# A change to a kernel

A Trainium2 kernel in raw Bass. Each change is traced through the code before it is run; then its result is given, and at the end why.

## The inputs

From the reference program:

~~~python
D_MODEL = 2048
BATCH = 1
SEQ = 256
DEPTH = 1
DEC_BATCH = 8
DEC_SEQ = 4
PAST_LEN = 256
PAGE_SIZE = 128
GDN_HEADS = 8
GDN_DK = 128
GDN_DV = 128
GDN_CONV = 4
GDN_CHUNK = 64
GDN_QK_W = GDN_HEADS * GDN_DK
GDN_V_W = GDN_HEADS * GDN_DV
DSA_HEADS = 8
DSA_KV_HEADS = 2
DSA_HEAD_DIM = 128
IDX_HEADS = 8
IDX_DIM = 64
IDX_SCALE = IDX_HEADS ** -0.5 * IDX_DIM ** -0.5
DSA_TOPK = 256
Q_BLOCK = 128
ROPE_THETA = 500000.0
ROPE_FRACTION = 4
D_FF = 5632
FFN_CONV = 3
NORM_EPS = 1e-6
kernel_name = "hybrid_gdn_dsa_convffn_decode_step"
~~~

The reference program's inputs, by name, type and shape:

~~~text
x_prompt: float32 [1, 256, 2048]
x_sample: float32 [8, 4, 2048]
c_prompt: float32 [1, 2048]
c_sample: float32 [8, 2048]
cache_k: float32 [1, 20, 128, 2, 128]
cache_v: float32 [1, 20, 128, 2, 128]
cache_idx_k: float32 [1, 20, 128, 64]
page_table: int32 [8, 2]
state_gdn: float32 [1, 8, 8, 128, 128]
state_gdn_conv: float32 [1, 8, 3, 3072]
state_ffn_conv: float32 [1, 8, 2, 11264]
w_ada: float32 [1, 2048, 12288]
b_ada: float32 [1, 12288]
g_norm1: float32 [1, 2048]
w_in: float32 [1, 2048, 10328]
w_gdn_conv: float32 [1, 4, 3072]
a_log: float32 [1, 8]
dt_bias: float32 [1, 8]
g_gdn_norm: float32 [1, 128]
w_gdn_out: float32 [1, 1024, 2048]
w_dsa_out: float32 [1, 1024, 2048]
w_o: float32 [1, 2048, 2048]
g_norm2: float32 [1, 2048]
w_up: float32 [1, 2048, 11264]
w_ffn_conv: float32 [1, 3, 11264]
b_ffn_conv: float32 [1, 11264]
w_down: float32 [1, 5632, 2048]
g_final: float32 [2048]
~~~

## The kernel

This version passes the check below. Parts that the changes do not touch are left out, as marked.

~~~python
from contextlib import ExitStack
import numpy as np
import concourse.bass as bass
from concourse import mybir
P = 128
D_MODEL, SEQ, DB, TS = 2048, 256, 8, 4
PAGE, PAST, NPOOL = 128, 256, 20
H, DK, CONV = 8, 128, 4
QH, KV, HD = 8, 2, 128
IH, ID = 8, 64
D_FF, FCONV = 5632, 3
ROPE_THETA, EPS = 500000.0, 1e-6
NS = DB * TS
N = SEQ + NS
NC = 1 + DB
NCP = NC + NC % 2
KT = D_MODEL // P
KS, CT = 4, 2
SLOT = KS * CT * P
RAW, RAW_A = 8, 4
RING, RING_A = 4, 2
QKV_T, Z_T, DSA_T = 3 * H, H, 16
FT = D_FF // P
FC = 4
NCH = FT // FC
LV = 7
# ... lines 27 to 32 left out
V_BADA = 0
V_G1 = V_BADA + 6 * KT
V_G2 = V_G1 + KT
V_GF = V_G2 + KT
# ... lines 37 to 40 left out
V_ALL = V_GN + 1
# ... lines 42 to 51 left out
def constants():
# ... lines 53 to 94 left out
    cs[:NS, PAST:] = np.where(np.arange(TS)[None, :] <= t[:, None], -NEG_TAKEN, NEG_MASK)
    c["causal_s"] = cs
# ... lines 97 to 108 stand in the diff
    ds = bass.ds
    ctx = ExitStack()
    with ctx:
        base0 = ((nc.sbuf_base + 31) // 32) * 32
        class Place:
            def __init__(self, at):
                self.at = at
            def take(self, name, shape, dt=f32):
                size = 4 * int(np.prod(shape[1:]))
                t = nc.alloc_sbuf_tensor_at(name, shape, dt, offset=self.at)
                self.at += (size + 31) // 32 * 32
                return t
        fixed = Place(base0)
        const_at = fixed.at
        consts = fixed.take("consts", [P, sum(CONST_SIZE.values())])
        cv, off = {}, 0
# ... lines 125 to 130 left out
        maskb = cv["maskb"].rearrange("p (b i) -> p b i", b=DB)
        rope = cv["rope"].rearrange("p (m n) -> p m n", m=4)
        rotm = cv["rotm"].rearrange("p (m n) -> p m n", m=2)
        causal = cv["causal"].rearrange("p (c k) -> p c k", c=2)
        causal_s, sel, eps_c, one_c = cv["causal_s"], cv["sel"], cv["eps"], cv["one"]
        vec = fixed.take("vec", [P, V_ALL])
        ada = fixed.take("ada", [P, 6 * KT, NC])
# ... lines 138 to 143 stand in the diff
        rest_a = Place(fixed.at).take("rest_a", [P, RAW_A, KS, CT * P], f32r)
        raw_a = fixed.take("raw_a", [P, RAW_A, KS, CT * P])
        hi_a = fixed.take("hi_a", [P, RING_A, KS, CT * P], f32r)
        ring_at = fixed.at
        hi_b = fixed.take("hi_b", [P, RING - RING_A, KS, CT * P], f32r)
        rest_b = Place(fixed.at).take("rest_b", [P, RAW - RAW_A, KS, CT * P], f32r)
        raw_b = fixed.take("raw_b", [P, RAW - RAW_A, KS, CT * P])
        raw = [raw_a[:, r, :, :] for r in range(RAW_A)] + [raw_b[:, r, :, :] for r in range(RAW - RAW_A)]
        rest = [rest_a[:, r, :, :] for r in range(RAW_A)] + [rest_b[:, r, :, :] for r in range(RAW - RAW_A)]
        w_hi = [hi_a[:, q, :, :] for q in range(RING_A)] + [hi_b[:, q, :, :] for q in range(RING - RING_A)]
# ... lines 154 to 160 left out
        qkv = pl.take("qkv", [P, QKV_T, N])
        z = pl.take("z", [P, Z_T, N])
        dsa_at = pl.at
        dsa = pl.take("dsa", [P, DSA_T, N])
# ... lines 165 to 279 left out
        for q_ in (pl, gq, dt_, mp, fp):
            assert q_.at <= nc.sbuf_usable_end, (q_.at, nc.sbuf_usable_end)
        bank = [ctx.enter_context(nc.psum_tensor(f"bank{i}", [P, 512], f32)) for i in range(8)]
        def sem(name):
            return ctx.enter_context(nc.semaphore(name))
        raw_in = [sem(f"raw_in{i}") for i in range(RAW)]
        raw_free = [sem(f"raw_free{i}") for i in range(RAW)]
# ... lines 287 to 293 stand in the diff
        sq_ready, sq_used, ssq_ready, rs_ready = sem("sq_ready"), sem("sq_used"), sem("ssq_ready"), sem("rs_ready")
        h_t, h_hi_ready, h_lo_ready = sem("h_t"), sem("h_hi_ready"), sem("h_lo_ready")
        conv_y, conv_used = sem("conv_y"), sem("conv_used")
        small_done = sem("small_done")
        row_dve, row_act, row_tr, row_end = sem("row_dve"), sem("row_act"), sem("row_tr"), sem("row_end")
        G = {n: sem("gdn_" + n) for n in (
            "sq ssq rowm bc nrm br qk gram kt e d t1 t1t x xs dt t kss ra rt rs u us kend qkd sa S1 ks rb sb o osq "
            "oss on sin spout ssout dve act").split()}
        X = {n: sem("dsa_" + n) for n in (
            "load rot rotd vt vtd iqm idx rel acc newk topk q rotq s m p pn pt ptm pts o on ot end outd ikn").split()}
        g_sig, mix_done = sem("g_sig"), sem("mix_done")
        x_done = sem("x_done")
        sil_done, act_ready, down_done = sem("sil_done"), sem("act_ready"), sem("down_done")
        y_ready = sem("y_ready")
        used = [0] * 4
        gbase = {}
        for name, groups, sets in (("ada1", 2 * KT // CT, 2), ("qkv", QKV_T // CT, 2), ("z", Z_T // CT, 2),
                                   ("dsa", DSA_T // CT, 2), ("small", 1, 1), ("ada2", 4 * KT // CT, 1),
                                   ("out", 4 * (KT // CT), 4), ("wo", KT // CT, 4),
                                   ("ffn", NCH * (2 * FC // CT + KT // CT), 4)):
# ... lines 314 to 316 left out
        def grp(name, sets, g, i=0, per=0):
            return g % sets, gbase[name][g % sets] + g // sets + i * (per // sets)
        stretches, uses = [], [0] * RAW
        for first, end, size in ((0, BASE["ada2"], RAW), (BASE["ada2"], BASE["out"], RAW_A), (BASE["out"], NSLOTS, RAW)):
            stretches.append((first, end, size, list(uses)))
            for s_ in range(end - first):
                uses[s_ % size] += 1
        def raw_at(name, j, i=0, per=0):
# ... lines 325 to 330 stand in the diff
        LO_DVE = BASE["qkv"] // 2
        block = ctx.enter_context(nc.Block())
        @block.sync
        def _(sp):
            def load(r, use, slot):
                sp.wait_ge(raw_free[r], use + 1)
# ... lines 337 to 358 left out
        def _(pool):
            for r in range(RAW):
                pool.sem_inc(raw_free[r], 1)
            pool.sem_inc(ring_free, RING)
            pool.sem_inc(sq_used, 2)
            pool.sem_inc(h_lo_ready, 2)
            def lo(name, j, i=0, per=0):
                r, _ = raw_at(name, j, i, per)
                q, cnt = split_at(name, j, i, per)
                pool.wait_ge(hi_ready, cnt + 1)
                nc.gpsimd.tensor_tensor(rest[r], raw[r], w_hi[q].bitcast(f32), ALU.subtract).then_inc(lo_ready, 1)
            def h_rest(base):
                with pool.Fori(0, KT // 2) as i:
                    for s_ in range(2):
                        pool.wait_ge(h_hi_ready, i * 2 + base + s_ + 1)
# ... lines 374 to 382 left out
            nc.gpsimd.tensor_tensor(cact[:, :, 1, :], c_f[:, :, :], cact[:, :, 0, :].bitcast(f32), ALU.subtract).then_inc(c_ready, 1)
# ... lines 384 to 395 left out
        def _(act):
            A_ = nc.scalar.activation
            act.sem_inc(conv_used, 2)
            for g_ in range(4):
                act.sem_inc(grp_free[g_], 1)
# ... lines 401 to 403 left out
            act.dma_start(vec[:, :], A["vec"]).then_inc(const_in, 16)
            act.dma_start(heads_v[:, :], A["heads_v"]).then_inc(const_in, 16)
            act.dma_start(ptab[:, :], A["ptab"]).then_inc(X["load"], 16)
            def hi(name, j, i=0, per=0):
                r, use = raw_at(name, j, i, per)
                q, cnt = split_at(name, j, i, per)
                act.wait_ge(raw_in[r], use * 16 + 16)
                act.wait_ge(ring_free, cnt + 1 + (RING - RING_A if name == "ada2" else 0))
                A_(w_hi[q], raw[r], ACT.Copy).then_inc(hi_ready, 1)
# ... lines 413 to 415 left out
            A_(cact[:, :, 0, :], c_f[:, :, :], ACT.Copy).then_inc(c_ready, 1)
            def norm_stats(n):
                with act.Fori(0, KT // 2) as i:
                    for s_ in range(2):
                        if n == 0:
                            for j in range(4):
                                hi("ada1", 4 * s_ + j, i, 8)
                        act.wait_ge(sq_used, i * 2 + n * KT + s_ + 1)
# ... lines 424 to 429 stand in the diff
            def h_round(base):
                with act.Fori(0, KT // 2) as i:
                    for s_ in range(2):
                        act.wait_ge(h_t, i * 2 + base + s_ + 1)
# ... lines 434 to 450 left out
            with act.Fori(0, 5) as i:
# ... lines 452 to 454 left out
                for j in range(4):
                    hi("qkv", LA + 4 + j, i, 8)
                silu_tiles(1, i, 2)
            for j in range(4):
                hi("qkv", 40 + LA + j)
            silu_tiles(10)
            for j in range(4):
# ... lines 462 to 469 stand in the diff
                act.drain()
                act.sem_inc(grp_free[bs], 1)
# ... lines 472 to 475 left out
            with act.Fori(0, 3) as i:
# ... lines 477 to 501 left out
            with act.Fori(0, H) as h:
                A_(sqb[:, 0, :], qkv[:, ds(h, 1), :].rearrange("p k n -> p (k n)"), ACT.Square)
                A_(sqb[:, 1, :], qkv[:, ds(h + H, 1), :].rearrange("p k n -> p (k n)"), ACT.Square).then_inc(G["sq"], 1)
# ... lines 505 to 511 left out
                for m in range(3):
                    last = A_(br[:, m, :], bank[4 + m][:, 0:N], ACT.Copy)
                last.then_inc(G["br"], 1)
# ... lines 515 to 517 left out
                for l in range(1, LV):
                    act.wait_ge(G["x"], h * (LV - 1) + l)
# ... lines 520 to 546 left out
            with ExitStack() as rs_:
                act.wait_ge(X["load"], 16)
                for b in range(DB):
                    for g in range(PAST // PAGE):
# ... lines 551 to 555 left out
                        act.dma_start(v_c[:, b, g, :],
                                      A["cv"][ds(pid, 1), :, :].rearrange("s p n -> (s p) n")).then_inc(X["load"], 16)
            act.wait_ge(X["rotd"], 7)
            act.dma_start(O["k"], dsa[:, QH:QH + KV, :].rearrange("p k n -> p (k n)")).then_inc(out_done, 16)
            act.dma_start(O["v"], dsa[:, QH + KV:QH + 2 * KV, :].rearrange("p k n -> p (k n)")).then_inc(out_done, 16)
# ... lines 561 to 567 left out
            for n in range(3 * IH):
                act.wait_ge(X["idx"], n + 1)
# ... lines 570 to 577 left out
            with act.Fori(0, QH) as h:
# ... lines 579 to 585 left out
                hi("ada2", 8 * H + 2, h, 8)
                hi("ada2", 8 * H + 3, h, 8)
                act.wait_ge(X["pt"], h + 1)
                A_(p_t[:, :, :].rearrange("p c n -> p (c n)"), bank[5][:, 0:3 * P], ACT.Copy).then_inc(X["pts"], 1)
# ... lines 590 to 597 stand in the diff
                last.then_inc(g_sig, 1)
                act.wait_ge(g_sig, (i * 2 + g0) * 2 + which + 1)
                act.sem_inc(grp_free[bs], 1)
# ... lines 601 to 604 left out
            def out_body(i, hold=0):
                for g0 in range(2):
                    for j in range(4):
                        hi("out", LA + 12 * g0 + j, i, 24)
                    gate_tiles(0, i, g0)
                    for j in range(4, 8):
                        hi("out", LA + 12 * g0 + j, i, 24)
                    gate_tiles(1, i, g0)
                    for j in range(8, 12):
# ... lines 614 to 621 stand in the diff
                    hi("wo", LA + j, i, 8)
            for j in range(24 + LA, 32):
                hi("wo", j)
# ... lines 625 to 628 left out
            def ffn_silu(c0, q0, i):
                for c in range(CT):
                    t = i * FC + c0 + c
                    act.wait_ge(conv_y, QKV_T + i * FC + c0 + c + 1)
                    A_(fsil[:, c, :], fy[:, c, :], ACT.Silu,
                       bias=vec[:, ds(t + V_BF, 1)]).then_inc(sil_done, 1)
# ... lines 635 to 655 left out
            act.wait_ge(down_done, NCH * KT)
# ... lines 657 to 660 left out
        def _(dve):
# ... lines 662 to 688 stand in the diff
                g_b = vec[:, gcol:gcol + KT].unsqueeze(2).to_broadcast([P, KT, NC])
                STT(amul[:, :, :], ada[:, (3 * sub + 1) * KT:(3 * sub + 2) * KT, :], 1.0, g_b, ALU.add, ALU.mult)
                dve.drain()
                dve.wait_ge(rs_ready, n + 1)
                with dve.Fori(0, KT // 2) as i:
# ... lines 694 to 705 left out
                    for s_ in range(2):
                        k = i * 2 + s_
                        sh = row(ada[:, ds(k + 3 * sub * KT, 1), :])
                        T_(hf[:, s_, SEQ:].rearrange("p (t b) -> p t b", b=DB), ht[:, s_, SEQ:].rearrange("p (t b) -> p t b", b=DB),
                           sh[:, 1:NC].unsqueeze(1).to_broadcast([P, TS, DB]), ALU.add).then_inc(h_t, 1)
# ... lines 711 to 715 left out
            def conv(psum, c, src, y, st, tile, tap0, taps, hist, ntile, keep):
# ... lines 717 to 719 left out
                for w_ in range(taps):
# ... lines 721 to 723 left out
                    if w_ == 0:
                        S_(y[:, c, 0:SEQ], sp_, wc, None, ALU.mult)
                        S_(y[:, c, SEQ:], ss_, wc, None, ALU.mult)
                        CP(row(keep[:, ds(tile, 1), :]), src[:, c, SEQ:SEQ + taps - 1])
                    else:
                        STT(y[:, c, 0:SEQ], sp_, wc, y[:, c, 0:SEQ], ALU.mult, ALU.add)
                        last = STT(y[:, c, SEQ:], ss_, wc, y[:, c, SEQ:], ALU.mult, ALU.add)
                    if w_ < taps - 1:
                        dve.drain()
# ... lines 733 to 740 stand in the diff
                        conv(bank[2 * bs + c], c, cin, cy, cst, t, V_WC, CONV, HI_S, QKV_T, cpt).then_inc(conv_y, 1)
                    dve.drain()
# ... lines 743 to 756 stand in the diff
            CP(sm_iw[:, :], bank[1][64:64 + H, 0:N])
            dve.drain()
            dve.sem_inc(grp_free[bs], 1)
            dve.sem_inc(small_done, 1)
            dve.wait_ge(row_act, 1)
            STT(sm_t[:, 1, :], sm_t[:, 0, :], 0.0, sm_a[:, :], ALU.max, ALU.add)
# ... lines 763 to 777 left out
            for c in range(2):
                S_(rows[:, 3, c * P:(c + 1) * P], rows[:, 0, c * P:(c + 1) * P], rows[:, 0, (c + 1) * P - 1:(c + 1) * P], None, ALU.subtract)
            T_(rows[:, 3, SEQ:].rearrange("p (t b) -> p t b", b=DB), rows[:, 0, SEQ:].rearrange("p (t b) -> p t b", b=DB),
               rows[:, 0, N - DB:N].unsqueeze(1).to_broadcast([H, TS, DB]), ALU.subtract).then_inc(row_dve, 1)
            dve.wait_ge(row_tr, 1)
            for t_, bk in ((gc_t, 2), (ke_t, 3)):
# ... lines 784 to 793 stand in the diff
                dve.wait_ge(G["nrm"], h + 1)
# ... lines 795 to 797 left out
                for c in range(2):
                    S_(e_p[:, c, :], br[:, 0, c * P:(c + 1) * P], gc_t[:, c, ds(h, 1)], 0.0, ALU.subtract, ALU.min)
# ... lines 800 to 843 left out
                for c in range(2):
                    T_(bt_p[:, :, c, :], at_p[:, c, :].unsqueeze(1).to_broadcast([P, LV - 1, P]), lev[:, 1:LV, :], ALU.mult)
                T_(bt_s[:, :], at_s[:, :], smask[0:NS, 2, :], ALU.mult)
                dve.wait_ge(G["t1t"], h + 1)
                CP(tt[:, 2:4, :].rearrange("p c n -> p (c n)"), bank[3][:, 0:2 * P])
                CP(tt_s[:, 1, :], bank[3][0:NS, 2 * P:2 * P + NS])
                dve.drain()
# ... lines 851 to 857 stand in the diff
                    T_(tv, tv, bank[5][:, 0:w_ * P], ALU.subtract)
                    if l == 1:
# ... lines 860 to 865 stand in the diff
                dve.sem_inc(G["S1"], 1)
                T_(st_out[:, :, :], st_in[:, :, :], br[:, 2, N - DB:N].unsqueeze(2).to_broadcast([P, DB, P]), ALU.mult)
# ... lines 868 to 875 left out
                for m, bk in enumerate((5, 7)):
                    so = st_out[:, 4 * m:4 * m + 4, :].rearrange("p b n -> p (b n)")
                    T_(so, so, bank[bk][:, :], ALU.add)
                dve.wait_ge(G["sb"], h + 1)
                STT(st_p[:, :], st_p[:, :], br[:, 2, SEQ - 1:SEQ], bank[3][:, 0:P], ALU.mult, ALU.add)
                CP(o_b[:, 0:SEQ], bank[2][:, 0:SEQ])
# ... lines 882 to 888 stand in the diff
                T_(o_b[:, :], o_b[:, :], row(z[:, ds(h, 1), :]), ALU.mult)
                dve.drain()
                CP(row(og_hi[:, ds(h, 1), :]), o_b[:, :])
# ... lines 892 to 897 stand in the diff
            turned = [(dsa[:, QH + m, :], 0) for m in range(KV)] + [(dsa[:, 12 + m, :], 1) for m in range(4)] + [(ikk[:, :], 1)]
# ... lines 899 to 934 left out
            sets = [(sc_p[:, 0, :], wk_p[:, 0, :], top8[:, 0, :]), (sc_p[:, 1, :], wk_p[:, 1, :], top8[:, 1, :]),
# ... lines 936 to 963 left out
            with dve.Fori(0, QH) as h:
# ... lines 965 to 996 left out
                CP(pn_t[0:NS, :], bank[6][0:NS, 2 * NS:3 * NS])
# ... lines 998 to 1000 left out
                for c in range(2):
                    S_(o_n[:, c, :], bank[7][:, c * P:(c + 1) * P], stat[:, 3, c:c + 1], None, ALU.mult)
# ... lines 1003 to 1023 stand in the diff
                        dve.sem_inc(grp_free[bs], 1)
                    for c in range(CT):
                        T_(mt[:, c, :], mt[:, c, :], sg[:, 1, c, :], ALU.add)
                    dve.drain()
                    for c in range(CT):
                        CP(row(mix[:, ds(i * 4 + 2 * g0 + c, 1), :]), mt[:, c, :])
# ... lines 1030 to 1035 left out
            def residual(psum, t, gate_tile, tmp):
                xt, gt = row(x[:, ds(t, 1), :]), row(ada[:, ds(gate_tile, 1), :])
                STT(xt[:, 0:SEQ], psum[:, 0:SEQ], gt[:, 0:1], xt[:, 0:SEQ], ALU.mult, ALU.add)
                T_(tmp.rearrange("p (t b) -> p t b", b=DB), psum[:, SEQ:N].rearrange("p (t b) -> p t b", b=DB),
                   gt[:, 1:NC].unsqueeze(1).to_broadcast([P, TS, DB]), ALU.mult)
                dve.drain()
                return T_(xt[:, SEQ:], xt[:, SEQ:], tmp, ALU.add)
# ... lines 1043 to 1050 stand in the diff
                    dve.drain()
                    dve.sem_inc(grp_free[bs], 1)
            scale_shift(1, 1)
            dve.drain()
# ... lines 1055 to 1062 stand in the diff
                    dve.drain()
# ... lines 1064 to 1071 stand in the diff
                    conv(bank[2 * bs + c], c, fin, fy, fst, t + FT, V_WF, FCONV, HI_F, 2 * FT, fpt)
                    dve.drain()
                    STT(act_f[:, c, :], fy[:, c, :], vec[:, ds(t + FT + V_BF, 1)], fsil[:, c, :], ALU.add, ALU.mult)
                dve.drain()
                dve.sem_inc(grp_free[bs], 1)
# ... lines 1077 to 1079 left out
                CP(ah, act_f[:, :, :])
                dve.drain()
                T_(al, act_f[:, :, :], ah.bitcast(f32), ALU.subtract)
                dve.drain()
# ... lines 1084 to 1091 stand in the diff
                        dve.sem_inc(down_done, 1)
                    dve.sem_inc(grp_free[bs], 1)
# ... lines 1094 to 1105 left out
            with dve.Fori(0, KT // 2) as i:
                for s_ in range(2):
                    k = i * 2 + s_
                    xt = row(x[:, ds(k, 1), :])
                    last = STT(xt, xt, vec[:, ds(k + V_GF, 1)], rsb[:, :], ALU.mult, ALU.mult)
# ... lines 1111 to 1113 left out
        def _(pe):
            MM = nc.tensor.matmul
            row = lambda a: a.rearrange("p k n -> p (k n)")
            def tr(out, in_, n):
                return nc.tensor.transpose(out, in_, ident[0:n, 0:n])
            def wait_rest(name, j, i, per):
                _, cnt = split_at(name, j, i, per)
                if name != "ada1":
                    pe.wait_ge(lo_ready, cnt + (1 - LO_DVE))
                elif j % 2 == 0:
# ... lines 1124 to 1154 stand in the diff
                pe.wait_ge(hi_ready, cnt + 1)
                for k in range(KS):
                    for c in range(CT):
                        w_ = w_hi[q][:, k, c * P:(c + 1) * P]
                        MM(banks[c][:, 0:N], w_, hi_of(k), start=(first and k == 0), stop=False)
                        ins = MM(banks[c][:, 0:N], w_, lo_of(k), start=False, stop=False)
                wait_rest(name, j, i, per)
                for k in range(KS):
                    for c in range(CT):
                        ins = MM(banks[c][:, 0:N], rest[r][:, k, c * P:(c + 1) * P], hi_of(k),
                                 start=False, stop=(last_ and k == KS - 1))
                        if k == 0 and c == 0:
                            ins.then_inc(ring_free, 1)
                ins.then_inc(raw_free[r], 1)
            def group(name, sets, g, j0, nslots, hi_t, lo_t, i=0, per_g=0, per_j=0, k0=0):
                bs, cnt = grp(name, sets, g, i, per_g)
                banks = (bank[2 * bs], bank[2 * bs + 1])
                pe.wait_ge(grp_free[bs], cnt + 1)
# ... lines 1173 to 1181 stand in the diff
                MM(bank[7][:, 0:N], ones, sq[:, s_ % 2, :], start=(s_ == 0), stop=(s_ == KT - 1)).then_inc(sq_used, 1)
            def norm_sum_all(n):
                for s_ in range(KT if n else 0):
                    norm_part(n, s_)
                pe.wait_ge(sq_used, (n + 1) * KT + 2)
                pe.sem_inc(ssq_ready, 1)
# ... lines 1188 to 1200 stand in the diff
            with pe.Fori(0, 6) as i:
                for g in range(2):
                    group("qkv", 2, g, 4 * g, 4, hh, hl, i, 2, 8)
            with pe.Fori(0, 2) as i:
# ... lines 1205 to 1209 left out
            group("small", 1, 0, 0, 4, hh, hl)
# ... lines 1211 to 1214 left out
                    ins = tr(bank[bk][0:w_, c * H:(c + 1) * H], rows[:, m, c * P:c * P + w_], H)
# ... lines 1216 to 1222 stand in the diff
                MM(bank[3][:, 0:N], ones, sqb[:, 1, :], start=True, stop=True).then_inc(G["ssq"], 1)
# ... lines 1224 to 1247 left out
                for l in range(1, LV):
                    pe.wait_ge(G["t"], h * LV + l)
                    for c in range(2):
                        if l == 1 and c == 1:
                            MM(bank[4][0:NS, 2 * P:2 * P + NS], bt_s[:, :], tt_s[:, 1, :], start=True, stop=True)
# ... lines 1253 to 1258 stand in the diff
                            MM(bank[6][0:NS, 0:NS], x_s[:, :], tt_s[:, 0, :], start=True, stop=True)
                        ins = MM(bank[5][:, c * P:(c + 1) * P], x_p[:, c, :], tt[:, c, :], start=True, stop=True)
                    if l < LV - 1:
# ... lines 1262 to 1264 left out
                pe.wait_ge(G["t"], h * LV + LV)
# ... lines 1266 to 1288 left out
                MM(bank[3][:, 0:P], kend[:, 1, :], u_p[:, :], start=True, stop=True).then_inc(G["sb"], 1)
# ... lines 1290 to 1295 stand in the diff
                if n >= 2:
                    pe.wait_ge(X["rotd"], n - 1)
                MM(bank[2 + n % 2][:, 0:N], rotm[:, kind, :], t_, start=True, stop=True).then_inc(X["rot"], 1)
            for c in range(2):
                for m in range(KV):
                    tr(bank[4][:, (c * KV + m) * P:(c * KV + m + 1) * P], dsa[:, QH + KV + m, c * P:(c + 1) * P], P)
# ... lines 1302 to 1308 left out
            for n in range(3 * IH):
# ... lines 1310 to 1321 left out
                ins.then_inc(X["idx"], 1)
# ... lines 1323 to 1329 stand in the diff
                kt_h = row(dsa[:, ds(kv + QH, 1), :])
                MM(bank[3][:, 0:P], q_r[:, 0:P], kt_h[:, 0:P], start=True, stop=True)
                MM(bank[3][:, P:P + SEQ], q_r[:, P:2 * P], kt_h[:, 0:SEQ], start=True, stop=True)
                for b in range(DB):
                    ins = MM(bank[4][0:NS, 0:L_S], q_m[:, b, :], row(kt_c[:, b, ds(kv, 1), :]), start=(b == 0), stop=(b == DB - 1))
# ... lines 1335 to 1352 left out
                for g in range(2):
                    for b in range(DB):
# ... lines 1355 to 1368 stand in the diff
            with pe.Fori(0, 4) as i:
                for g0 in range(2):
                    j = 12 * g0
                    group("out", 4, 4 * g0, j, 4, hh, hl, i, 8, 24)
                    group("out", 4, 4 * g0 + 1, j + 4, 4, hh, hl, i, 8, 24)
                    group("out", 4, 4 * g0 + 2, j + 8, 2, oh, ol, i, 8, 24)
# ... lines 1375 to 1410 left out
def kernel(**inputs):
    import concourse.bacc as bacc
    from concourse.bass_utils import run_bass_kernel_spmd
    I = {k: np.asarray(v) for k, v in inputs.items()}
# ... lines 1415 to 1418 left out
    small = np.concatenate([ik_w, ik_w, pad(a_w, 32), pad(b_w, 32), pad(iw_w, 64)], 1)
# ... lines 1420 to 1432 left out
    for i in range(NCH):
        g0, v0 = up[2 * i], up[FT // 2 + 2 * i]
# ... lines 1435 to 1494 left out
~~~

## The check

Each version is built for the chip and then run in the instruction-level simulator with its race detector on. The run must end, and the outputs must be finite and agree with the reference within bounds. A version can fail by a data race, a semaphore race, a deadlock, NaN or inf, wrong values, a read of memory that it has not written, or a refusal by the build. The simulator fills memory that was never written with NaN and refuses most reads of bytes that still belong to an earlier tile. The race detector takes semaphore waits and drains, with what follows from them, as order. Queue order serves between TensorE's matmuls and transposes, except in the row-tile case below; on another engine it does not order a compute instruction's write after an earlier compute instruction's read, whatever the distance. It also counts as data races, when nothing orders them, two engines on one PSUM bank and 32-partition quadrant, reads included; two matmuls from different row tiles of one tiling mode into one bank and quadrant; and two Pool instructions in which different Q7 cores both read or both write the same 16 partitions, the cores being counted from each operand's start partition. A wait on an engine's compute instruction covers its earlier compute instructions. Most reads of SBUF or PSUM bytes last written under another tensor's name are refused, padding included.

## Change 1, to the kernel above

~~~diff
--- before.py
+++ after.py
@@ -97,12 +97,14 @@
     sel = np.zeros((P, H), f)
     sel[:H] = np.eye(H)
     c["sel"] = sel
+    c["fold"] = np.zeros((P, NCP), f)
+    c["fold"][:2 * NCP] = np.concatenate([np.eye(NCP)] * 2)
     c["eps"] = np.full((P, 1), EPS, f)
     c["one"] = np.ones((P, 1), f)
     return c
 CONST_SIZE = {"ident": P, "ones": P, "incl": P, "lev": LV * P, "smask": 4 * NS, "maskb": DB * NS,
               "bcol": DB, "rope": 4 * N, "rotm": 2 * P, "causal": 2 * SEQ, "causal_s": L_S,
-              "sel": H, "eps": 1, "one": 1}
+              "sel": H, "fold": NCP, "eps": 1, "one": 1}
 def decoder_step(nc, A, O):
     f32, f32r, i32 = mybir.dt.float32, mybir.dt.float32r, mybir.dt.int32
     ALU, ACT, AX = mybir.AluOpType, mybir.ActivationFunctionType, mybir.AxisListType
@@ -138,6 +140,7 @@
         cact = fixed.take("cact", [P, KT, 2, NCP], f32r)
         ptab = fixed.take("ptab", [1, DB * (PAST // PAGE)], i32)
         heads_v = fixed.take("heads_v", [H, 2])
+        cond_t = Place(fixed.at).take("cond_t", [2 * NCP, CT * P])
         rsb = fixed.take("rsb", [P, N])
         h_hi = fixed.take("h_hi", [P, KT, N], f32r)
         h_lo = fixed.take("h_lo", [P, KT, N], f32r)
@@ -287,7 +290,8 @@
         hi_ready = sem("hi_ready")
         lo_ready, lo_dve = sem("lo_ready"), sem("lo_dve")
         ring_free = sem("ring_free")
-        grp_ready = [sem(f"grp_ready{i}") for i in range(4)]
+        cond_cp = sem("cond_cp")
+        cond_done = sem("cond_done")
         grp_free = [sem(f"grp_free{i}") for i in range(4)]
         const_in, x_in, x_back, out_done = sem("const_in"), sem("x_in"), sem("x_back"), sem("out_done")
         c_ready = sem("c_ready")
@@ -325,6 +329,17 @@
             s_ = BASE[name] + j
             first, _, size, before = next(t for t in stretches if t[0] <= s_ < t[1])
             return (s_ - first) % size, before[(s_ - first) % size] + (s_ - first) // size + i * (per // size)
+        def wait_group(eng, name, g, i=0, per=0):
+            if name == "out":
+                j, per_j = 12 * (g // 4) + (3, 7, 9, 11)[g % 4], 3 * per
+            elif name == "ffn":
+                n, m = divmod(g - 4, 12)
+                j = 4 * g + 3 if g < 4 else 16 + 24 * n + (m if n == NCH - 1 else (3, 7, 8, 9, 10, 11, 12, 13, 14, 15, 19, 23)[m])
+                per_j = 2 * per
+            else:
+                j, per_j = 4 * g + 3, 4 * per
+            r, use = raw_at(name, j, i, per_j)
+            eng.wait_ge(raw_free[r], use + 2)
         def split_at(name, j, i=0, per=0):
             s_ = BASE[name] + j
             return s_ % (RING_A if BASE["ada2"] <= s_ < BASE["out"] else RING), s_ + i * per
@@ -424,6 +439,8 @@
                         A_(sq[:, s_, :], x[:, ds(i * 2 + s_, 1), :].rearrange("p k n -> p (k n)"),
                            ACT.Square).then_inc(sq_ready, 1)
                 act.wait_ge(ssq_ready, n + 1)
+                if n == 0:
+                    act.wait_ge(cond_done, KT)
                 A_(rsb[:, :], bank[7][:, 0:N], ACT.Ln, bias=eps_c, scale=1.0 / D_MODEL)
                 act.drain()
                 A_(rsb[:, :], rsb[:, :], ACT.Exp, scale=-0.5).then_inc(rs_ready, 1)
@@ -462,8 +479,8 @@
                 hi("qkv", 44 + LA + j)
             silu_tiles(11)
             def z_tiles(g, i=0, per=0):
-                bs, cnt = grp("z", 2, g, i, per)
-                act.wait_ge(grp_ready[bs], cnt + 1)
+                bs, _ = grp("z", 2, g)
+                wait_group(act, "z", g, i, per)
                 for c in range(CT):
                     t = i * (per * CT) + g * CT + c
                     A_(z[:, ds(t, 1), :].rearrange("p k n -> p (k n)"), bank[2 * bs + c][:, 0:N], ACT.Silu)
@@ -590,8 +607,8 @@
                 for j in range(4, 8):
                     hi("ada2", 8 * H + j, h, 8)
             def gate_tiles(which, i, g0):
-                bs, cnt = grp("out", 4, 4 * g0 + which, i, 8)
-                act.wait_ge(grp_ready[bs], cnt + 1)
+                bs, _ = grp("out", 4, 4 * g0 + which)
+                wait_group(act, "out", 4 * g0 + which, i, 8)
                 act.wait_ge(mix_done, i * 2 + g0 + 1)
                 for c in range(CT):
                     last = A_(sg[:, which, c, :], bank[2 * bs + c][:, 0:N], ACT.Sigmoid)
@@ -614,8 +631,8 @@
                         hi("out", LA + 12 * g0 + j, i, 24)
             with act.Fori(0, 4) as i:
                 out_body(i)
-            bs, cnt = grp("out", 4, 4 * (KT // CT) - 1)
-            act.wait_ge(grp_ready[bs], cnt + 1)
+            bs, _ = grp("out", 4, 4 * (KT // CT) - 1)
+            wait_group(act, "out", 4 * (KT // CT) - 1)
             act.dma_start(x[:, :, :].rearrange("p k n -> p (k n)"), A["x"]).then_inc(x_back, 16)
             with act.Fori(0, 3) as i:
                 for j in range(8):
@@ -662,27 +679,34 @@
             V = nc.vector
             T_, S_, STT, CP = V.tensor_tensor, V.tensor_scalar, V.scalar_tensor_tensor, V.tensor_copy
             row = lambda a: a.rearrange("p k n -> p (k n)")
-            def cond(base, tiles):
-                for c in range(CT):
-                    S_(row(ada[:, ds(tiles + c, 1), :]), bank[base + c][:, NCP:NCP + NC], vec[:, ds(tiles + c + V_BADA, 1)], None, ALU.add)
-                dve.drain()
-                for c in range(CT):
-                    a_ = row(ada[:, ds(tiles + c, 1), :])
-                    last = T_(a_, bank[base + c][:, 0:NC], a_, ALU.add)
-                return last
+            def cond_copy(name, g, sets, i=0, per=0):
+                wait_group(dve, name, g, i, per)
+                CP(cond_t[:, :], bank[2 * (g % sets)][0:2 * NCP, 0:CT * P]).then_inc(cond_cp, 1)
+            def cond_bias(name, g, sets, i=0, per=0):
+                n0 = g + (2 * KT // CT if name == "ada2" else 0)
+                dve.wait_ge(cond_done, i * per + (n0 + 1))
+                t = i * (per * CT) + n0 * CT
+                T_(ada[:, ds(t, CT), :], bank[2 * (g % sets) + 1][:, 0:CT * NCP].rearrange("p (c n) -> p c n", c=CT)[:, :, 0:NC],
+                   vec[:, ds(t + V_BADA, CT)].unsqueeze(2).to_broadcast([P, CT, NC]), ALU.add).then_inc(grp_free[g % sets], 1)
             dve.sem_inc(mix_done, 1)
             dve.wait_ge(x_in, 32)
             dve.wait_ge(const_in, 48)
-            with dve.Fori(0, KT // CT) as i:
-                for g in range(2):
+            def ada1_pair(first, i=0):
+                for g in (first, first + 1):
                     for j in (4 * g + 1, 4 * g + 3):
                         r, _ = raw_at("ada1", j, i, 8)
                         q, n = split_at("ada1", j, i, 8)
                         dve.wait_ge(hi_ready, n + 1)
                         T_(rest[r], raw[r], w_hi[q].bitcast(f32), ALU.subtract).then_inc(lo_dve, 1)
-                    bs, cnt = grp("ada1", 2, g, i, 2)
-                    dve.wait_ge(grp_ready[bs], cnt + 1)
-                    cond(2 * bs, (i * 2 + g) * CT).then_inc(grp_free[bs], 1)
+                        if j % 4 == 1 and g > 0:
+                            cond_bias("ada1", g - 1, 2, i, 2)
+                    cond_copy("ada1", g, 2, i, 2)
+            dve.sem_inc(cond_cp, 2)
+            ada1_pair(0)
+            with dve.Fori(0, KT // CT - 2) as i:
+                ada1_pair(2, i)
+            ada1_pair(KT - 2)
+            cond_bias("ada1", KT - 1, 2)
             dve.drain()
             def scale_shift(n, sub):
                 gcol = V_G1 if n == 0 else V_G2
@@ -733,8 +757,8 @@
                 return last
             with dve.Fori(0, 6) as i:
                 for g in range(2):
-                    bs, cnt = grp("qkv", 2, g, i, 2)
-                    dve.wait_ge(grp_ready[bs], cnt + 1)
+                    bs, _ = grp("qkv", 2, g)
+                    wait_group(dve, "qkv", g, i, 2)
                     for c in range(CT):
                         t = i * 4 + 2 * g + c
                         dve.wait_ge(conv_used, t + 1)
@@ -743,14 +767,14 @@
                     dve.sem_inc(grp_free[bs], 1)
             with dve.Fori(0, 4) as i:
                 for g in range(2):
-                    bs, cnt = grp("dsa", 2, g, i, 2)
-                    dve.wait_ge(grp_ready[bs], cnt + 1)
+                    bs, _ = grp("dsa", 2, g)
+                    wait_group(dve, "dsa", g, i, 2)
                     for c in range(CT):
                         last = CP(row(dsa[:, ds(i * 4 + 2 * g + c, 1), :]), bank[2 * bs + c][:, 0:N])
                     dve.drain()
                     dve.sem_inc(grp_free[bs], 1)
-            bs, cnt = grp("small", 1, 0)
-            dve.wait_ge(grp_ready[bs], cnt + 1)
+            bs, _ = grp("small", 1, 0)
+            wait_group(dve, "small", 0)
             CP(ikk[:, :], bank[0][:, 0:N])
             CP(sm_a[:, :], bank[1][0:H, 0:N])
             CP(sm_b[:, :], bank[1][32:32 + H, 0:N])
@@ -784,10 +808,6 @@
                 CP(t_[:, 0:2, :].rearrange("p c h -> p (c h)"), bank[bk][:, 0:2 * H])
                 CP(t_[0:NS, 2, :], bank[bk][0:NS, 2 * H:3 * H])
             dve.drain()
-            def ada2(n, it):
-                bs, cnt = grp("ada2", 1, n, it, 2)
-                dve.wait_ge(grp_ready[bs], cnt + 1)
-                cond(0, 2 * KT + (it * 2 + n) * CT).then_inc(grp_free[bs], 1)
             with dve.Fori(0, H) as h:
                 q_h, k_h, v_h = (row(qkv[:, ds(h + m * H, 1), :]) for m in range(3))
                 S_(rows_m[:, :, :], rows[:, 0:3, :], sel[0:H, ds(h, 1)], None, ALU.mult).then_inc(G["rowm"], 1)
@@ -851,7 +871,7 @@
                 dve.sem_inc(G["t"], 1)
                 for l in range(1, LV):
                     if l == 5:
-                        ada2(0, h)
+                        cond_copy("ada2", 0, 1, h, 2)
                     dve.wait_ge(G["dt"], h * (LV - 1) + l)
                     w_ = 4 if l < LV - 1 else 2
                     tv = tt[:, 0:w_, :].rearrange("p c n -> p (c n)")
@@ -860,6 +880,7 @@
                         T_(tt_s[:, 0, :], tt_s[:, 0, :], bank[6][0:NS, 0:NS], ALU.subtract)
                     dve.drain()
                     dve.sem_inc(G["t"], 1)
+                cond_bias("ada2", 0, 1, h, 2)
                 dve.wait_ge(G["sa"], h + 1)
                 CP(st_p[:, :], bank[3][:, 0:P])
                 dve.drain()
@@ -882,7 +903,7 @@
                 T_(o_b[:, SEQ:], bank[2][:, SEQ:N], o_add[:, :], ALU.add)
                 dve.drain()
                 dve.sem_inc(G["o"], 1)
-                ada2(1, h)
+                cond_copy("ada2", 1, 1, h, 2)
                 dve.wait_ge(G["on"], h + 1)
                 STT(o_b[:, :], o_b[:, :], vec[:, V_GN:V_GN + 1], nrm[:, 0, :], ALU.mult, ALU.mult)
                 dve.drain()
@@ -892,6 +913,7 @@
                 dve.drain()
                 T_(row(og_lo[:, ds(h, 1), :]), o_b[:, :], row(og_hi[:, ds(h, 1), :]).bitcast(f32), ALU.subtract)
                 dve.drain()
+                cond_bias("ada2", 1, 1, h, 2)
                 dve.wait_ge(G["spout"], h * 16 + 16)
                 dve.wait_ge(G["ssout"], h * 16 + 16)
                 dve.sem_inc(G["dve"], 1)
@@ -1003,21 +1025,23 @@
                 S_(o_ns[:, :], bank[2][0:NS, 0:P], stat[0:NS, 3, 2:3], None, ALU.mult)
                 dve.drain()
                 dve.sem_inc(X["on"], 1)
-                ada2(0, h + H)
+                cond_copy("ada2", 2 * H, 1, h, 2)
                 dve.wait_ge(X["ot"], h + 1)
                 CP(row(do_hi[:, ds(h, 1), :]), bank[3][:, 0:N])
                 dve.drain()
                 T_(row(do_lo[:, ds(h, 1), :]), bank[3][:, 0:N], row(do_hi[:, ds(h, 1), :]).bitcast(f32), ALU.subtract)
                 dve.drain()
-                ada2(1, h + H)
+                cond_bias("ada2", 2 * H, 1, h, 2)
+                cond_copy("ada2", 2 * H + 1, 1, h, 2)
+                cond_bias("ada2", 2 * H + 1, 1, h, 2)
                 dve.sem_inc(X["end"], 1)
             dve.wait_ge(out_done, 16 * 5)
             with dve.Fori(0, 4) as i:
                 for g0 in range(2):
                     for which in range(2):
-                        bs, cnt = grp("out", 4, 4 * g0 + 2 + which, i, 8)
+                        bs, _ = grp("out", 4, 4 * g0 + 2 + which)
                         dve.wait_ge(g_sig, (i * 2 + g0) * 2 + which + 1)
-                        dve.wait_ge(grp_ready[bs], cnt + 1)
+                        wait_group(dve, "out", 4 * g0 + 2 + which, i, 8)
                         for c in range(CT):
                             T_(mt[:, c, :] if which == 0 else sg[:, 1, c, :], bank[2 * bs + c][:, 0:N], sg[:, which, c, :], ALU.mult)
                         dve.drain()
@@ -1043,8 +1067,8 @@
             dve.wait_ge(x_back, 16)
             with dve.Fori(0, 2) as i:
                 for g in range(4):
-                    bs, cnt = grp("wo", 4, g, i, 4)
-                    dve.wait_ge(grp_ready[bs], cnt + 1)
+                    bs, _ = grp("wo", 4, g)
+                    wait_group(dve, "wo", g, i, 4)
                     for c in range(CT):
                         t = i * 8 + 2 * g + c
                         residual(bank[2 * bs + c], t, t + 2 * KT, mt[:, c, 0:NS]).then_inc(x_done, 1)
@@ -1055,8 +1079,8 @@
             V.memset(fin[:, :, 0:FCONV - 1], 0.0)
             dve.wait_ge(const_in, 80)
             def ffn_gate(g, idx, half, i, per):
-                bs, cnt = grp("ffn", 4, g, idx, per)
-                dve.wait_ge(grp_ready[bs], cnt + 1)
+                bs, _ = grp("ffn", 4, g)
+                wait_group(dve, "ffn", g, idx, per)
                 for c in range(CT):
                     t = i * FC + 2 * half + c
                     conv(bank[2 * bs + c], c, fin, fy, fst, t, V_WF, FCONV, HI_F, 2 * FT, fpt)
@@ -1064,8 +1088,8 @@
                     dve.sem_inc(conv_y, 1)
                 dve.sem_inc(grp_free[bs], 1)
             def ffn_val(g, idx, half, i, per):
-                bs, cnt = grp("ffn", 4, g, idx, per)
-                dve.wait_ge(grp_ready[bs], cnt + 1)
+                bs, _ = grp("ffn", 4, g)
+                wait_group(dve, "ffn", g, idx, per)
                 for c in range(CT):
                     t = i * FC + 2 * half + c
                     dve.wait_ge(sil_done, t + 1)
@@ -1084,8 +1108,8 @@
                 dve.sem_inc(act_ready, 1)
             def ffn_down(g, idx, per):
                 for m in range(KT // CT):
-                    bs, cnt = grp("ffn", 4, g + m, idx, per)
-                    dve.wait_ge(grp_ready[bs], cnt + 1)
+                    bs, _ = grp("ffn", 4, g + m)
+                    wait_group(dve, "ffn", g + m, idx, per)
                     for c in range(CT):
                         residual(bank[2 * bs + c], 2 * m + c, 2 * m + c + 5 * KT, dtmp[:, :])
                         dve.drain()
@@ -1124,31 +1148,34 @@
                     pe.wait_ge(lo_ready, i * (per // 2) + (j // 2 + 1))
                 else:
                     pe.wait_ge(lo_dve, i * (per // 2) + (j // 2 + 1))
-            def cond(name, g, j0, sets, i=0, per_g=0, per_j=0, only=None):
-                bs, cnt = grp(name, sets, g, i, per_g)
-                if only is None or only == 0:
-                    pe.wait_ge(grp_free[bs], cnt + 1)
-                for s_ in range(KT // KS) if only is None else (only,):
-                    j = j0 + s_
-                    r, use = raw_at(name, j, i, per_j)
-                    q, n = split_at(name, j, i, per_j)
-                    pe.wait_ge(hi_ready, n + 1)
-                    for k in range(KS):
-                        for c in range(CT):
-                            last = MM(bank[2 * bs + c][:, 0:2 * NCP], w_hi[q][:, k, c * P:(c + 1) * P],
-                                      cact[:, s_ * KS + k, :, :].rearrange("p m n -> p (m n)"),
-                                      start=(s_ == 0 and k == 0), stop=False)
-                    wait_rest(name, j, i, per_j)
-                    for k in range(KS):
-                        for c in range(CT):
-                            last = MM(bank[2 * bs + c][:, 0:NCP], rest[r][:, k, c * P:(c + 1) * P],
-                                      cact[:, s_ * KS + k, 0, :], start=False, stop=(s_ * KS + k == KT - 1))
-                            if k == 0 and c == 0:
-                                last.then_inc(ring_free, 1)
-                    last.then_inc(raw_free[r], 1)
-                    if s_ == KT // KS - 1:
-                        pe.wait_ge(raw_free[r], use + 2)
-                        pe.sem_inc(grp_ready[bs], 1)
+            def cond(name, g, sets, s_, i=0, per=0):
+                j = 4 * g + s_
+                if s_ == 0:
+                    n0 = g + (2 * KT // CT if name == "ada2" else 0)
+                    pe.wait_ge(cond_cp, i * per + (n0 + 3 - sets))
+                r, _ = raw_at(name, j, i, 4 * per)
+                q, n = split_at(name, j, i, 4 * per)
+                out = bank[2 * (g % sets)]
+                pe.wait_ge(hi_ready, n + 1)
+                for k in range(KS):
+                    MM(out[0:2 * NCP, 0:CT * P], cact[:, s_ * KS + k, :, :].rearrange("p m n -> p (m n)"), w_hi[q][:, k, :],
+                       start=(s_ == 0 and k == 0), stop=False)
+                wait_rest(name, j, i, 4 * per)
+                for k in range(KS):
+                    last = MM(out[0:NCP, 0:CT * P], cact[:, s_ * KS + k, 0, :], rest[r][:, k, :],
+                              start=False, stop=(s_ * KS + k == KT - 1))
+                    if k == 0:
+                        last.then_inc(ring_free, 1)
+                last.then_inc(raw_free[r], 1)
+            def turn(name, g, sets, i=0, per=0):
+                n0 = g + (2 * KT // CT if name == "ada2" else 0)
+                bs, cnt = grp(name, sets, g, i, per)
+                pe.wait_ge(cond_cp, i * per + (n0 + 3))
+                pe.wait_ge(grp_free[bs], cnt + 1)
+                for c in range(CT):
+                    last = MM(bank[2 * bs + 1][:, c * NCP:(c + 1) * NCP], cond_t[:, c * P:(c + 1) * P],
+                              cv["fold"][0:2 * NCP, :], start=True, stop=True)
+                last.then_inc(cond_done, 1)
             def slot(name, j, hi_of, lo_of, banks, first, last_, i=0, per=0):
                 r, _ = raw_at(name, j, i, per)
                 q, cnt = split_at(name, j, i, per)
@@ -1173,9 +1200,6 @@
                 for s_ in range(nslots):
                     slot(name, j0 + s_, lambda k: hi_t(s_ * KS + k), lambda k: lo_t(s_ * KS + k), banks,
                          s_ == 0, s_ == nslots - 1, i, per_j)
-                r, use = raw_at(name, j0 + nslots - 1, i, per_j)
-                pe.wait_ge(raw_free[r], use + 2)
-                pe.sem_inc(grp_ready[bs], 1)
             hh, hl = (lambda k: h_hi[:, k, :]), (lambda k: h_lo[:, k, :])
             def norm_part(n, s_, i=0):
                 pe.wait_ge(sq_ready, 2 * i + (n * KT + s_ + 1))
@@ -1188,13 +1212,17 @@
             pe.wait_ge(const_in, 48)
             pe.wait_ge(c_ready, 2)
             def ada1_pair(first, i=0):
-                for g in range(2):
-                    cond("ada1", first + g, 4 * (first + g), 2, i, 2, 8)
-                    norm_part(0, first + g, i)
+                for g in (first, first + 1):
+                    for s_ in range(KT // KS):
+                        cond("ada1", g, 2, s_, i, 2)
+                        if s_ == 1 and g > 0:
+                            turn("ada1", g - 1, 2, i, 2)
+                    norm_part(0, g, i)
             ada1_pair(0)
             with pe.Fori(0, KT // CT - 2) as i:
                 ada1_pair(2, i)
             ada1_pair(KT - 2)
+            turn("ada1", KT - 1, 2)
             norm_sum_all(0)
             pe.wait_ge(h_lo_ready, KT + 2)
             pe.wait_ge(h_hi_ready, KT)
@@ -1216,7 +1244,7 @@
             ins.then_inc(row_tr, 1)
             with pe.Fori(0, H) as h:
                 def fill(n):
-                    cond("ada2", n // 4, 4 * (n // 4), 1, h, 2, 8, only=n % 4)
+                    cond("ada2", n // 4, 1, n % 4, h, 2)
                 pe.wait_ge(G["rowm"], h + 1)
                 pe.wait_ge(G["sq"], h + 1)
                 MM(bank[2][:, 0:N], ones, sqb[:, 0, :], start=True, stop=True)
@@ -1253,6 +1281,8 @@
                         ins = MM(bank[4][:, c * P:(c + 1) * P], bt_p[:, l - 1, c, :], tt[:, 2 + c, :], start=True, stop=True)
                     ins.then_inc(G["x"], 1)
                     fill(l - 1)
+                    if l == LV - 1:
+                        turn("ada2", 0, 1, h, 2)
                     pe.wait_ge(G["xs"], h * (LV - 1) + l)
                     for c in range(2):
                         if l == 1 and c == 1:
@@ -1290,6 +1320,7 @@
                 fill(7)
                 pe.wait_ge(G["osq"], h + 1)
                 MM(bank[7][:, 0:N], ones, sqb[:, 0, :], start=True, stop=True).then_inc(G["oss"], 1)
+                turn("ada2", 1, 1, h, 2)
                 pe.wait_ge(G["dve"], h + 1)
             turned = [(dsa[:, QH + m, :], 0) for m in range(KV)] + [(dsa[:, 12 + m, :], 1) for m in range(4)] + [(ikk[:, :], 1)]
             for n, (t_, kind) in enumerate(turned):
@@ -1323,7 +1354,7 @@
             pe.wait_ge(X["rel"], 3 * IH)
             with pe.Fori(0, QH) as h:
                 def fill(n):
-                    cond("ada2", 2 * H + n // 4, 8 * H + 4 * (n // 4), 1, h, 2, 8, only=n % 4)
+                    cond("ada2", 2 * H + n // 4, 1, n % 4, h, 2)
                 kv = (h >> 2).with_bounds(min_val=0, max_val=KV - 1)
                 MM(bank[2][:, 0:N], rotm[:, 0, :], row(dsa[:, ds(h, 1), :]), start=True, stop=True).then_inc(X["rotq"], 1)
                 pe.wait_ge(X["q"], h + 1)
@@ -1355,14 +1386,16 @@
                         MM(bank[2][0:NS, 0:P], p_tm[:, g, b, :], v_c[:, b, g, ds(kv * HD, HD)], start=(g == 0 and b == 0), stop=False)
                 MM(bank[2][0:NS, 0:P], pn_t[:, :], vtok_s[:, ds(kv * HD, HD)], start=False, stop=True).then_inc(X["o"], 1)
                 fill(3)
-                fill(4)
                 pe.wait_ge(X["on"], h + 1)
                 for c in range(2):
                     tr(bank[3][:, c * P:(c + 1) * P], o_n[:, c, :], P)
                 tr(bank[3][:, SEQ:N], o_ns[:, :], NS).then_inc(X["ot"], 1)
+                fill(4)
+                turn("ada2", 2 * H, 1, h, 2)
                 fill(5)
                 fill(6)
                 fill(7)
+                turn("ada2", 2 * H + 1, 1, h, 2)
                 pe.wait_ge(X["end"], h + 1)
             oh, ol = (lambda k: og_hi[:, k, :]), (lambda k: og_lo[:, k, :])
             dh, dl = (lambda k: do_hi[:, k, :]), (lambda k: do_lo[:, k, :])
~~~

### Trace

1. Hunks in order.
 - `constants`/`CONST_SIZE`: `fold` added between `sel` and `eps` in both, NCP = 10 columns, two stacked 10x10 identities.
 - `cond_t` [20, 256] f32 at `fixed.at`, just before `rsb` is taken there.
 - `grp_ready[4]` removed; `cond_cp`, `cond_done` added.
 - `wait_group` waits on `raw_free[r]` for `use + 2`.
 - ACT: `cond_done` wait before the first `rsb` write; z, gate and x-reload waits replaced.
 - DVE: `cond_copy` (bank 2bs to `cond_t`), `cond_bias` (bank 2bs+1 plus bias to `ada`), peeled ada1 loop; ada2 calls split; qkv, dsa, small, out, wo, ffn waits replaced.
 - PE: `cond` swaps operands, `turn` multiplies by `fold`; the group-end wait and `sem_inc` go; `fill(4)` in DSA moves after `X["ot"]`.

2. Mathematics. `cact[..].rearrange("p m n -> p (m n)")` is the stationary operand, 20 columns: rows 0-9 of the output are the hi part, 10-19 the lo part. Moving is `w_hi[q][:, k, :]`, 256 columns, half a bank. The rest part adds to rows 0:10 only. `turn` gives `cond_t[:, c*P:(c+1)*P].T @ fold[0:20]`, [128, 10], the sum of rows n and n+10. That equals the old lo-plus-hi sum. Bias tile t = 2·n0 + 4i: ada2 g=0 gives 32 = 2·KT, g=16 gives 64, last h=7 g=17 gives 66+28 = 94, so 94 and 95 of 96. Correct.

3. Does the pad column matter? The old code never used column 9 of a result. Now rows 9 and 19 are contracted against zeros, so a NaN there would spread. `A_(cact[:, :, 0, :], c_f[:, :, :], ACT.Copy)` and the Pool subtraction read the whole of `c_f`, pad included, in a version that passes, so those bytes were written. Their value is set in unprinted lines; nothing shows it non-finite.

4. PSUM bits. The first matmul has `start` and covers 0:20 in quadrant 0; the Trainium skill's PSUM page says this clears the bank for that quadrant, and later ones add. The rest part to 0:10 adds where bits are set. The two `turn` matmuls each have `start`: the second clears bits, not data, and neither accumulates. Columns 0:20 hold both. K = 20 starts at partition 0, so these share one row tile; K = 128 is another mode. All outputs are fp32.

5. `cond_cp` counts. DVE adds 2, then one per copy: after copy n it is n+3. PE at slot 0, sets=2, waits n0+1: g=0 needs 1, g=1 needs 2, g=2 needs 3 = copy 0 done, the last reader of bank 0. ada2, sets=1: n0=16 needs 18 = copy 15; n0=17 needs 19 = copy 16. `turn` waits n0+3 = its own copy. Last: n0=47 waits 50, and total is 2+48. The counts hold.

6. `cond` no longer waits for `grp_free`. Could the first ada2 fill hit bank 0 while DVE reads `small`? PE passes `pe.wait_ge(G["rowm"], h + 1)` first, and DVE issues that instruction after the `CP`s of bank 0 and 1; a wait covers earlier ones. Closed. Bank 1 is written by `turn`, which does wait `grp_free[bs]` for cnt+1. ada1's first turn is met by ACT's initial increment; turn 2 needs bias 0. Group qkv 0 needs 1+8 = 9, supplied by eight biases per set.

7. ada1 progress, first trip. DVE: subtract slot 1, subtract 3, copy 0 (waits slot 3). g=1: subtract 5, bias 0 waits `cond_done` 1. PE consumes slots 4 and 5 (slot 5's DVE rest exists), then turn 0 needs copy 0 (done): `cond_done` = 1. DVE goes on to slot 7 and copy 1. Middle, i=0 g=2: bias g=1 waits 2, PE turn 1 after slot 9. End: g=15 waits 15, then `cond_bias(15)` waits 16 against `turn("ada1", KT - 1, 2)`. ACT's `hi` calls need only earlier slots consumed. No cycle.

8. `cond_t` reuse. Copy n+1 always follows bias n, which waited for turn n's last matmul. That orders the write after PE's read, and also copy after copy through `cond_cp`. GDN: bias 0 precedes copy 1; DSA: bias 2H precedes copy 2H+1; bias of the second group precedes `G["dve"]` or `X["end"]`.

9. Alias with `rsb`. 1024 bytes fit in 1152. ACT writes `rsb` after `cond_done` ≥ 16, hence after all ada1 turns. DVE reads `rsb` in `scale_shift`; the ada2 copies write it much later, after drains. Each copy writes all 20x256 elements before PE reads them, so the name is right. The second norm's ACT write follows `ssq_ready`, after all turns. Other overlays of that region are unprinted.

10. GDN order. Copy 0 at DVE l=5 needs fill(3), issued at PE l=4. PE l=5 fill(4) waits that copy, which depends on nothing later in PE. Turn 0 follows fill(5) at l=6; bias 0 comes after DVE's l=6, needing dt 6, which PE issues after the turn. Copy 1 needs fill(7), issued before the `osq` wait; turn 1 follows `oss`, and DVE's `G["on"]` wait is fed by `oss`. No cycle.

11. DSA. fill(4) now stands after `X["on"]`. Copy 2H needs fill(3), before it. ACT's hi 6 needs slot 4 consumed, but lines 590-591 put hi 4-7 after the `pts` copy, so `X["on"]` does not hang on it in the printed ACT code. Pool's loop is unprinted. DVE does ot, bias 2H (PE after fill 4), copy 2H+1 (fill 7), bias, end.

12. `wait_group`. Pool gives `raw_free` one and each consumed slot one, so use+2 means that slot's last matmul finished. The same expression stood on PE; now the consumer waits directly and covers both banks. Mapping: out, slots 4,4,2,2 give 3,7,9,11 per 12, per_j = 24; last g=31 gives 95. wo: per_j 16, 8 groups, 32 slots. qkv/dsa: 8. ffn: 12 groups, 24 slots, so 2·per; the table ends at 7 after two up groups, 8-15 downs, 19 and 23, and the last chunk is m alone. The PE ffn order is left out. The count 16+10·24+8 = 264 = 11·24 agrees.

13. Operands. `cond_copy` reads PSUM, writes SBUF; `cond_bias` has one PSUM input. `cond_t` and `fold` are both fp32. `consts` grows 40 bytes; the total cannot be formed.

14. Weighing. No fault found in printed lines. The riskiest new access is the DVE write of `cond_t` over bytes PE reads and `rsb` owns; `dve.wait_ge(cond_done, ...)` and ACT's `cond_done` wait close it. Residual doubt lies in the unprinted ffn order, the pad value, and space. The forecast is that it passes.

Verdict before the run: it passes the check (chance of passing: 82 in 100).

### Result

The version passed the check.

## Why change 1 passed

A near version failed with a data race:

~~~text
RaceCondition: Single-core race (core 0)
WRITE(rsb_56) without proper synchronization with prior op READ(cond_t_55) which is PE instruction #559, but this WRITE is only synchronized with PE instructions through #558.
Prior Instruction I-5427 :  PE Matmult wait:S[grp_free1]>=8 out=[dt.float32@bank3_set:[[512, 128], [1, 10]]] in=[dt.float32@consts_49_set+3860:[[3872, 20], [1, 10]], dt.float32@cond_t_55_set:[[256, 20], [1, 128]]] start_tensor_calc=True stop_tensor_calc=True tile_size=(32, 128) tile_position=(0, 0) 
[cut]
~~~

From that version to this one:

~~~diff
--- before.py
+++ after.py
@@ -440,4 +440,6 @@
                            ACT.Square).then_inc(sq_ready, 1)
                 act.wait_ge(ssq_ready, n + 1)
+                if n == 0:
+                    act.wait_ge(cond_done, KT)
                 A_(rsb[:, :], bank[7][:, 0:N], ACT.Ln, bias=eps_c, scale=1.0 / D_MODEL)
                 act.drain()
~~~

The weakest place is the first ACT write of `rsb` over the bytes of `cond_t`, both placed at `fixed.at`. `ssq_ready` cannot guard it. In `norm_sum_all(0)` PE waits `sq_used` for 16 + 2 = 18, which the last `norm_part` matmul meets; `turn("ada1", KT - 1, 2)` is issued after that matmul, and `pe.sem_inc(ssq_ready, 1)` is attached to no matmul. The Trainium skill's PSUM page says a sequencer increment shows earlier instructions dispatched, not complete.

The passing version adds, for n == 0, `act.wait_ge(cond_done, KT)`. `cond_done` is incremented by the second matmul of each `turn`; ada1 has 16 turns, so 16 means the last has finished reading `cond_t`.

The near version lacks only this wait. Its message names a write of `rsb` ordered through PE #558, while #559 reads `cond_t`. #559 waits `grp_free1` >= 8 and writes 10 columns of bank 3. For g = 15, bs = 1 and cnt = 7, so it is the first matmul of the last turn. The writer's engine is cut; it is likely the `Ln`. The second norm needs no such wait, as its `norm_part` matmuls follow every turn. The rule comes from the check's definition of order and that page.

The trace in hindsight. The forecast was right. Step 9 decided it: it found the shared bytes and cited `cond_done` ≥ 16; step 14 called the DVE write of `cond_t` the riskiest access, and named ACT's `cond_done` wait as one of the two that close the overlap. It did not spell out that `ssq_ready` alone leaves the last turn's two matmuls uncovered, which the near run shows. Steps 3 (value of the pad column), 11 (Pool's loop), 12 (PE ffn order) and 13 (space) rested on left-out lines. The pass settles these for the simulator and the build; it does not settle them for a chip.

To carry over. When a buffer is laid over bytes that another engine still reads, check that the wait before the overwrite is fed by the last reading instruction itself, by a later compute instruction of that engine or by an explicit drain; an increment issued after the last read but attached to none, behind a wait on an earlier matmul, does not cover it.
